# Transformer block with gated branches, feed-forward and Strassen-style down projection

A Trainium2 kernel in Tile, and a series of changes to it. Each change is traced through the code, then its result is given.

As a rule a weight piece is loaded into a `wraw` tile and split into a high part (`whi`, on ScalarE) and a remainder (`wlo`, on VectorE), and TensorE sums the products of the parts in PSUM. Three gated branches build `mac`, an output projection over `mh` and `ml` follows, and a loop over 44 feed-forward tiles fills `gh` and `gl`, eleven rows to a tile. The down projection runs two passes, `FIRST` and `SECOND`, one letter per step: `P` multiplies one row, `Q` and `Y` multiply a pair with seven products, and `K` in `SECOND` prepares weights for the final loop. For a `Y`, `weight_sums` has computed the weight combinations earlier, and they come from the DRAM tile `made`. In the down projection `fixed` chains the ScalarE and the VectorE work and `in_line` chains the matmuls in code order; other instructions are ordered by their data and by the slots of their tags.

## The inputs

The reference program's inputs, by name, type and shape:

~~~text
x: float32 [1, 256, 2048]
norm_mix_pre: float32 [1, 2048]
norm_mix_post: float32 [1, 2048]
norm_ffn_pre: float32 [1, 2048]
norm_ffn_post: float32 [1, 2048]
w_in: float32 [1, 2048, 12848]
conv_a_w: float32 [1, 31, 1024]
conv_a_b: float32 [1, 1024]
ln_a_g: float32 [1, 1024]
ln_a_b: float32 [1, 1024]
w_a_out: float32 [1, 1024, 2048]
ln_b_g: float32 [1, 1024]
ln_b_b: float32 [1, 1024]
sg_w: float32 [1, 8, 128, 128]
sg_b: float32 [1, 8, 128]
w_b_out: float32 [1, 1024, 2048]
cmp_pe_k: float32 [1, 32, 64]
cmp_w1_k: float32 [1, 32, 64, 256]
cmp_w2_k: float32 [1, 256, 64]
cmp_pe_v: float32 [1, 32, 64]
cmp_w1_v: float32 [1, 32, 64, 256]
cmp_w2_v: float32 [1, 256, 64]
w_c_out: float32 [1, 1024, 2048]
w_o: float32 [1, 2048, 2048]
w_up: float32 [1, 2048, 11264]
ffn_conv_w: float32 [1, 3, 11264]
ffn_conv_b: float32 [1, 11264]
w_down: float32 [1, 5632, 2048]
~~~

## The kernel

This version passes the check below. Parts that the changes do not touch are left out, as marked.

~~~python
from collections import deque
from contextlib import ExitStack
import concourse.bass as bass
import concourse.tile as tile
from concourse import mybir
from concourse._compat import with_exitstack
F32 = mybir.dt.float32
R = mybir.dt.float32r
AF = mybir.ActivationFunctionType
ALU = mybir.AluOpType
AX = mybir.AxisListType
PSUM = bass.MemoryType.PSUM
D = 2048
T = 256
KT = 16
FF = 5632
NFT = FF // 128
EPS = 1e-6
EARLY = [(0, 1), (2, 3), (4, 5), (6, 7), (8, 9), (11, 12), (13, 14), (15, 16), (17, 18), (19, 20)]
LATE = [(22, 23), (24, 25)]
PLAIN = [*range(26, 33), 10, 21, *range(33, NFT)]
PAIRS = EARLY + LATE
FIRST = "PPYPPYPLQPPYLYPPPPQPQQPPPYYPYPQPPP"
SECOND = "PPPRRRRYWPWYPWPYWQGQPYPQPYKPPKQPPYPPPBQQKK"
MADE = [(p, j) for p, steps in enumerate((FIRST, SECOND)) for j, c in enumerate(c for c in steps if c in "QY") if c == "Y"]
BA, BB, BC, BG = 2100, 2200, 2200, 2500
PR = 1000
WARM = [512] * 12 + [128] * 2
S1, S2, S3 = 6, 12, 14
TINY = 1e-30
NEG = -1e30
C_NMP, C_NFP, C_CW, C_CB, C_LG, C_LB, C_PK, C_PV, C_FW, C_FB = 0, 16, 32, 280, 288, 296, 304, 320, 336, 600
N_FP = 688
K_MK, K_CA, K_C1, K_BM, K_KM, K_RJ, K_ID, K_END = 0, 256, 288, 320, 448, 512, 516, 644
@with_exitstack
def block(ctx: ExitStack, tc: tile.TileContext, x, xf, fp, cst, rows, sgw, w1, w2, wf_a, wt_bv, wf_bu, wf_c,
          wt_vs, wf_q, wt_g, wt_p, wt_o, wf_up, wt_dn, wt_dq, out):
    nc = tc.nc
    V, S, PE, G = nc.vector, nc.scalar, nc.tensor, nc.gpsimd
    PZ = ctx.enter_context(tc.tile_pool(name="pz", bufs=1))
    P0 = ctx.enter_context(tc.tile_pool(name="p0", bufs=1))
    PH_ctx = ExitStack()
    PH = PH_ctx.enter_context(tc.tile_pool(name="ph", bufs=1, side="right"))
    PS = ctx.enter_context(tc.tile_pool(name="ps", bufs=4, space=PSUM))
    marks = set()
    PB = {}
    def banks(single, double):
        if PB:
            PB["ctx"].close()
        PB["ctx"] = ctx.enter_context(ExitStack())
        PB["pool"] = PB["ctx"].enter_context(tc.tile_pool(name=f"pb{single}{len(marks)}", bufs=single, space=PSUM))
        PB["double"] = double
    def bank(shape, name):
        return PB["pool"].tile(shape, F32, tag="bg", name=name)
    def two_banks(shape, name):
        return PB["pool"].tile(shape, F32, tag="bg2", bufs=PB["double"], name=name)
    def row(i0, n):
        return bass.AP(tensor=rows.tensor, offset=rows.offset + i0, ap=[[0, 128], [1, n]])
    bg = deque()
    debt = [0.0]
    def pump(ns):
        debt[0] = min(debt[0], 0.0) + ns if not bg else debt[0] + ns
        while bg and debt[0] > 0:
            try:
                debt[0] -= next(bg[0])
            except StopIteration:
                bg.popleft()
    uid = [0]
    behind = []
    def fetch(src, n):
        uid[0] += 1
        raw = P0.tile([128, 1024], F32, tag="wraw", bufs=5, name=f"wraw{uid[0]}")
        fetched[0] = nc.sync.dma_start(raw[:, :n], src).ins
        return raw
    fetched = [None]
    def rests(name):
        return P0.tile([128, 1152], R, tag="wlo", bufs=4, name=name)
    def spread(k):
        return k % 8 * 128 + (0, 16, 20)[(k > 0) + (k == KT - 1)]
    def split2(raw):
        hi = P0.tile([128, 1024], R, tag="whi", bufs=4, name="s" + raw.name)
        lo = rests("r" + raw.name)[:, 0:1024]
        for c in (slice(0, 512), slice(512, 1024)):
            with chained():
                a = S.activation(hi[:, c], raw[:, c], AF.Copy)
                v = V.tensor_sub(lo[:, c], raw[:, c], hi[:, c].bitcast(F32))
            chain[:] = [a.ins, v.ins]
        return hi, lo
    chain = []
    def chained():
        order = ExitStack()
        for ins in chain:
            order.enter_context(tc.issue_after(ins))
        return order
    def piece(src, n, into=None, first=None):
# ... lines 96 to 99 left out
        else:
            hi = P0.tile([128, 1024], R, tag="whi", bufs=4, name=f"whi{uid[0]}")
# ... lines 102 to 114 left out
    def apart(lo, raw, hi, first, do=None):
        for a, b, to in ((0, 128, 0), (128, 1024, 144)) if first else ((0, 896, 16), (896, 1024, 916)):
            x = (lo[:, to:to + b - a], raw[:, a:b], hi[:, a:b].bitcast(F32))
            if do:
                do(V, V.tensor_sub, *x)
            else:
                V.tensor_sub(*x)
    def granule(src, feat=False):
        return [piece(src[:, a:a + 1024], 1024, first=not a if feat else None) for a in (0, 1024)]
    def ftile(src, mov):
        hs = granule(src, True)
        ps = PS.tile([128, 2, T], F32, tag="acc", name=f"ps{uid[0]}")
        mm_f(ps, hs, mov)
        return ps
    def mm_f(ps, ws, mov):
        for run in lumps(ps, ws, mov):
            run()
    def lumps(ps, ws, mov, t=None):
        ts = slice(0, T) if t is None else slice(t * 128, t * 128 + 128)
        n = 8 * len(ws)
        m = 8 if n > 8 else 7
        def h(ks):
            for k in ks:
                c = (k % 8) * 128
                ins = PE.matmul(ps[:, :, ts], lhsT=ws[k // 8][0][:, c:c + 128], rhs=mov[:, k, :, ts],
                                start=(k == 0 and not t), stop=(k == n - 1), skip_group_check=t is not None).ins
            return ins
        def l(ks):
            for k in ks:
                c = spread(k)
                ins = PE.matmul(ps[:, 1, ts], lhsT=ws[k // 8][1][:, c:c + 128], rhs=mov[:, k, 0, ts], start=False,
                                stop=False, skip_group_check=True).ins
            return ins
        return [lambda: h(range(m)), lambda: l(range(n)), lambda: h(range(m, n))]
    pe_last = [None]
    def in_line(work, *args):
        with tc.issue_after(pe_last[0]):
            pe_last[0] = work(*args)
    def mm_t(ps, xh, xl, hi, lo, first, last):
        PE.matmul(ps, lhsT=xh, rhs=hi, start=first, stop=False)
        PE.matmul(ps, lhsT=xh, rhs=lo, start=False, stop=False)
        return PE.matmul(ps, lhsT=xl, rhs=hi, start=False, stop=last).ins
    def until(name):
        while name not in marks:
            try:
                debt[0] -= next(bg[0])
            except StopIteration:
                bg.popleft()
    def mark(name):
        marks.add(name)
        yield 0
    T1 = {}
    def fsum(ps, dst, scale=1.0, rb=None):
        t1 = T1["pool"].tile([128, T], F32, tag="q", bufs=T1["bufs"], name=f"t1_{uid[0]}")
        with tc.high_priority(offset=int(PR)):
            S.activation(t1, ps[:, 1], AF.Copy)
            V.tensor_add(t1 if rb is not None else dst, ps[:, 0], t1)
            if rb is not None:
                V.scalar_tensor_tensor(dst, t1, scale, rb, op0=ALU.mult, op1=ALU.mult)
    act_last = [None]
    def rsqrt(pool, var, n, nm):
        if n == T:
            y, t = q1("rsy" + nm), q1("rst" + nm)
        else:
            y = pool.tile([128, n], F32, tag=f"rs_y{n}", bufs=2, name="rsy" + nm)
            t = pool.tile([128, n], F32, tag=f"rs_t{n}", bufs=2, name="rst" + nm)
        act_last[0] = S.activation(y, var, AF.Sqrt).ins
        V.reciprocal(y, y)
        V.tensor_mul(t, y, y)
        V.scalar_tensor_tensor(t, t, -0.5, var, op0=ALU.mult, op1=ALU.mult)
        V.scalar_tensor_tensor(y, t, 1.5, y, op0=ALU.add, op1=ALU.mult)
        return y
    fps = PZ.tile([128, N_FP], F32, name="fps")
    idn = PH.tile([128, 128], F32, name="idn")
    P1c = ExitStack()
    P1 = P1c.enter_context(tc.tile_pool(name="p1", bufs=1))
    T1["pool"], T1["bufs"] = P1, 12
    def q1(name, shape=(128, T)):
        return P1.tile(list(shape), F32, tag="q", bufs=12, name=name)
    def s16(pool, shape, dt, name):
        return pool.tile(shape, dt, tag="s16", bufs=1 if pool is P0 else 3, name=name)
    def s8(shape, dt, name):
        return P1.tile(shape, dt, tag="s8", bufs=4, name=name)
    xt = s16(P1, [128, KT, T], F32, "xt")
    raws = []
    def xin(a, b, queue=nc.sync):
        with ExitStack() as after:
            if a >= 4:
                after.enter_context(tc.issue_after(fetched[0]))
            fetched[0] = queue.dma_start(xt[:, a:b], xf[:, a:b]).ins
    xin(0, 1, S)
    S.dma_start(fps[:, 0:C_CW], fp[:, 0:C_CW])
    xin(1, 2, S)
    raws.append(fetch(wt_bv[0, :, 0:512], 512))
# ... lines 209 to 214 left out
    warm = PZ.tile([128, 1], F32, name="warm")
# ... lines 216 to 219 left out
    wz = P1.tile([128, 512], mybir.dt.bfloat16, tag="q", bufs=12, name="wz")
    G.memset(wz, 1.0)
    wp0 = PS.tile([128, 512], F32, tag="acc", name="warm0")
    for n in WARM:
        PE.matmul(wp0[:, 0:n], lhsT=wz[:, 0:128], rhs=wz[:, 0:n], start=True, stop=True)
    cs = P1.tile([128, K_END - 128], F32, name="cs")
    ones = P1.tile([128, 128], F32, name="ones")
    G.memset(ones, 1.0 / 1024)
    def diag(r, nm):
        dg = q1(f"dg{nm}", (128, 128)) if nm[0] == "h" else small(f"dg{nm}", (128, 128))
        return dg, V.tensor_scalar(dg, ident, r, None, op0=ALU.mult).ins
    def norm1(parts, nm, n=1):
        v = PZ.tile([128, n], F32, tag=f"ssv{n}", bufs=4, name="ssv" + nm)
        V.reduce_sum(v, parts, axis=AX.X)
        variance[0] = V.tensor_scalar(v, v, 1.0 / D, EPS, op0=ALU.mult, op1=ALU.add).ins
        return rsqrt(PZ, v, n, nm)
    variance = [None]
    junk = P0.tile([128, 512], mybir.dt.bfloat16, name="junk")
    hT = PH.tile([128, KT, 2, T], R, tag="hT", name="hT")
    PH.tile([128, 120], F32, name="fill")
    def enter(k):
        w = fps[:, C_NMP + k:C_NMP + k + 1]
        with chained():
            a = S.activation(hT[:, k, 0], xt[:, k], AF.Copy, scale=w)
            v = V.scalar_tensor_tensor(hT[:, k, 1], xt[:, k], w, hT[:, k, 0].bitcast(F32), op0=ALU.mult,
                                       op1=ALU.subtract)
        chain[:] = [a.ins, v.ins]
    sq = s8([128, 4, T], F32, "sq")
    def square(k):
        i = k % 3 + 1 if k else 0
        with chained():
            a = S.activation(sq[:, i], xt[:, k], AF.Square)
            if k:
                v = V.tensor_add(sq[:, 0], sq[:, 0], sq[:, i])
                chain[:] = [a.ins, v.ins]
# ... lines 255 to 257 left out
    rh = P1.tile([128, 2], F32, name="rh")
# ... lines 259 to 263 left out
    def tables(i):
        if i == 0:
            nc.sync.dma_start(fps[:, C_CW:], fp[:, C_CW:])
            G.tensor_scalar(fps[:, C_CW:C_CB], fps[:, C_CW:C_CB], 0.5, None, op0=ALU.mult)
        elif i == 1:
            nc.sync.dma_start(cs, cst[:, 0:K_END - 128])
        elif i == 2:
            nc.sync.dma_start(rgb.rearrange("p a n -> p (a n)"), row(4096, 2048))
        elif i == 4:
            nc.sync.dma_start(rsg[:, 0], sgw)
            for g in range(8):
                G.affine_select(rsg[:, 0, g], rsg[:, 0, g], pattern=[[1, 128]], compare_op=ALU.is_ge, fill=0.0,
                                base=0, channel_multiplier=-1)
        elif i == 5:
            nc.sync.dma_start(rsg[:, 1].rearrange("p g t -> p (g t)"), row(6144, 1024))
    def rms_sum():
        ssp = bank([128, 2], "ssp")
        for t in range(2):
            in_line(lambda: PE.matmul(ssp[:, t:t + 1], lhsT=sq[:, 0, t * 128:t * 128 + 128], rhs=ones[:, 0:1],
                                      start=True, stop=True).ins)
        with tc.high_priority(offset=int(PR)):
            v = PZ.tile([128, 2], F32, tag="ssv2", bufs=4, name="ssvx")
            V.tensor_scalar(v, ssp, 1024.0 / D, EPS, op0=ALU.mult, op1=ALU.add)
            r0 = rsqrt(PZ, v, 2, "x")
            V.tensor_scalar(rh, r0, 0.5, None, op0=ALU.mult)
            return r0, [diag(r0[:, t:t + 1], f"h{t}")[0] for t in range(2)]
    def rms_all(dgs):
        rbp = bank([128, T], "rbp")
        for t in range(2):
            in_line(lambda: PE.matmul(rbp[:, t * 128:t * 128 + 128], lhsT=ones, rhs=dgs[t], start=True, stop=True).ins)
        with tc.high_priority(offset=int(PR)):
            S.activation(rb, rbp, AF.Copy, scale=1024.0)
# ... lines 296 to 299 left out
    pv = {(cb, t): PS.tile([128, 512], F32, tag="acc", name=f"pv{cb}_{t}") for cb in range(2) for t in range(2)}
# ... lines 301 to 340 left out
    def gelus(cb):
        for t in range(2):
            with tc.high_priority(offset=int(PR)):
                S.activation(vb[:, t, cb * 512:cb * 512 + 512], pv[cb, t], AF.Gelu, scale=r0[:, t:t + 1])
# ... lines 345 to 352 left out
    def lnb_gen():
        mv = P1.tile([128, 2, 2], F32, name="mv")
        st = P1.tile([128, 2, 2, 6], F32, name="bst")
# ... lines 356 to 360 left out
        var = P1.tile([128, 2], F32, name="bvar")
# ... lines 362 to 378 left out
    def conv_gen(i):
        js = (2 * i, 2 * i + 1)
        def w(j, k):
            return fps[:, C_CW + j * 31 + k:C_CW + j * 31 + k + 1]
        for j in js:
            S.activation(ca[:, j], hb[:, j, 30:286], AF.Identity, bias=fps[:, C_CB + j:C_CB + j + 1],
                         scale=w(j, 30))
        for k in range(30):
            for j in js:
                V.scalar_tensor_tensor(ca[:, j], hb[:, j, k:k + T], w(j, k), ca[:, j], op0=ALU.mult,
                                       op1=ALU.add)
                yield 400
    def lna_gen():
        def total(acc, nm):
            ps = bank([128, T], "lnp" + nm)
            PE.matmul(ps, lhsT=ones, rhs=acc, start=True, stop=True)
            return ps
# ... lines 396 to 431 left out
    BUDGET = BA
# ... lines 433 to 447 left out
    BUDGET = BB
    ub = s8([128, 8, T], F32, "ub")
    Bt_box = {}
    def sg_gen(gi):
        ps = bank([128, 2, 128], f"psg{gi}")
        for t in range(2):
# ... lines 454 to 475 left out
    BUDGET = BC
# ... lines 477 to 481 left out
    kcb = P1.tile([128, 2, 32], F32, name="kcb")
    vbd = P1.tile([128, 2, 4, 128], F32, name="vbd")
# ... lines 484 to 506 left out
    def cmp_gen(kv):
# ... lines 508 to 528 left out
        hid = P1.tile([128, 2, 64], F32, tag="hid", bufs=2, name=f"hid{kv}")
        for h in range(2):
            th = P1.tile([128, 64], F32, tag="hth", bufs=2, name=f"hth{kv}{h}")
# ... lines 532 to 556 left out
    sel = P1.tile([128, 64], F32, name="sel")
# ... lines 558 to 569 left out
    gsg = P1.tile([128, 2, 48], F32, name="gsg")
    pvs = [[PS.tile([128, 304 if b == 0 else 256], F32, tag="acc", name=f"pvs{t}{b}") for b in range(2)]
# ... lines 572 to 595 left out
    def cmp_attn(qt):
# ... lines 597 to 603 left out
        m = P1.tile([128, 16], F32, tag="cm", name=f"cm{qt}")
        def bc(a):
            return a[:, None, :].to_broadcast([128, 16, 16])
        def bi(a):
            return a[:, :, None].to_broadcast([128, 16, 16])
        V.tensor_add(e, psf, bc(cs[:, K_CA + qt * 16:K_CA + qt * 16 + 16]))
# ... lines 610 to 629 left out
    def in_turns(work):
        last = None
        for out, lhsT, rhs, start, stop in work:
            with ExitStack() as order:
                if last is not None:
                    order.enter_context(tc.issue_after(last))
                last = PE.matmul(out, lhsT=lhsT, rhs=rhs, start=start, stop=stop, skip_group_check=True).ins
    half = [slice(0, 64), slice(64, 128)]
    class Unit:
        def __init__(self, qt, gg, br):
            self.at = qt, gg, br
            self.nm = f"{qt}{gg}{br}"
        def scores(self):
# ... lines 643 to 649 left out
            m = self.m = P1.tile([128, 2, 8], F32, tag="am", bufs=2, name="am" + self.nm)
# ... lines 651 to 707 left out
    def attn():
        units = [Unit(qt, gg, br) for qt in range(2) for gg in range(2) for br in range(2)]
        yield from units[0].scores()
        for n, u in enumerate(units):
            if n + 1 < len(units):
                yield from units[n + 1].scores()
            yield from u.weights()
            if u.at[2] == 0:
                O = bank([128, 4, 128], "O" + u.nm)
            yield from u.values(O)
    for qt in range(2):
        bg.append(cmp_attn(qt))
    def alloc_C():
        Ct_box["t"] = s16(P1, [128, 8, 2, T], R, "Ct")
        Ct_box["ep"] = s16(P1, [128, 2, 2, 4, T], F32, "ep")
        banks(2, 1)
        yield 0
    def single():
        banks(4, 0)
        yield 0
    bg.append(alloc_C())
    bg.append(attn())
    bg.append(single())
    bg.append(mark("C"))
    BUDGET = BG
    mac = s16(P0, [128, 2, D], F32, "mac")
    mix = {}
    made = tc.dram_tile([max(len(MADE), 1), 128, 2560], F32, name="made")
    def after(x):
        y = now[0][:, 0:2].bitcast(F32)[:, 0:1] if now[0] is junk else now[0][:, 0:1].bitcast(F32)
        V.tensor_copy(x[:, 0:1], y)
    def weight_sums(quads, room):
        for n in quads:
            p, j = MADE[n]
            y = room(n)
            L, U = slice(0, 512), slice(512, 1024)
            b, a, t = y[:, 0:1024], y[:, 1024:2048], y[:, 2048:2560]
            for x in (b, a):
                after(x)
            G.dma_start(b, wt_dq[p, j][:, 0:1024])
            G.dma_start(a, wt_dq[p, j][:, 1024:])
            yield
            yield
            after(t)
            V.tensor_sub(t, b[:, L], a[:, U])
            G.dma_start(made[n, :, 1024:1536], t)
            yield
            V.tensor_sub(a[:, U], a[:, U], a[:, L])
            G.dma_start(made[n, :, 0:1024], a)
            yield
            V.tensor_sub(b[:, L], b[:, L], a[:, U])
            yield
            V.tensor_sub(b[:, U], b[:, U], b[:, L])
            G.dma_start(made[n, :, 1536:], b)
            yield
            yield
    MIXER = min(len(MADE), 6)
    making, now = weight_sums(range(MIXER), lambda n: P1.tile([128, 2560], F32, tag="wsum", name=f"wsum{n}")), [None]
    def branch(bi, act_of):
        for cb in range(4):
            pg = [PS.tile([128, 512], F32, tag="acc", name=f"pg{bi}{cb}{t}") for t in range(2)]
            for q in range(4):
                hs = granule(wt_g[(bi * 4 + cb) * 4 + q])
                for k in range(4 * q, 4 * q + 4):
                    hi, lo = hs[(k % 4) // 2]
                    c = slice((k % 2) * 512, (k % 2) * 512 + 512)
                    for t in range(2):
                        ts = slice(t * 128, t * 128 + 128)
                        mm_t(pg[t], hT[:, k, 0, ts], hT[:, k, 1, ts], hi[:, c], lo[:, c], k == 0, k == KT - 1)
                now[0] = hs[1][1]
                if bi >= 1:
                    next(making, None)
                if q < 3:
                    pump(BUDGET)
            tgs = {}
            for t in range(2):
                for a in range(2):
                    tgs[t, a] = q1(f"mg{bi}{cb}{t}{a}")
                    with tc.high_priority(offset=int(PR)):
                        S.activation(tgs[t, a], pg[t][:, a * 256:a * 256 + 256], AF.Tanh, scale=rh[:, t:t + 1])
            marks.add("gates")
            pump(BUDGET)
            py = [PS.tile([128, 512], F32, tag="acc", name=f"py{bi}{cb}{t}") for t in range(2)]
            for q in range(2):
                hs = granule(wt_p[(bi * 4 + cb) * 2 + q])
                if cb == 0 and q == 0:
                    until("BAC"[bi])
                    if bi == 2:
                        mix["h"] = s16(P1, [128, KT, T], R, "mh")
                        mix["l"] = s16(P1, [128, KT, T], R, "ml")
                act = act_of()
                for k in range(4 * q, 4 * q + 4):
                    hi, lo = hs[(k % 4) // 2]
                    c = slice((k % 2) * 512, (k % 2) * 512 + 512)
                    for t in range(2):
                        ts = slice(t * 128, t * 128 + 128)
                        mm_t(py[t], act[:, k, 0, ts], act[:, k, 1, ts], hi[:, c], lo[:, c], k == 0, k == 7)
                now[0] = hs[1][1]
                if bi >= 1:
                    next(making, None)
                if q == 0:
                    pump(BUDGET)
            for t in range(2):
                for a in range(2):
                    cc = slice(cb * 512 + a * 256, cb * 512 + a * 256 + 256)
                    y = mac[:, t, cc] if bi == 0 else tgs[t, a]
                    with tc.high_priority(offset=int(PR)):
                        V.scalar_tensor_tensor(y, tgs[t, a], 1.0, py[t][:, a * 256:a * 256 + 256], op0=ALU.add,
                                               op1=ALU.mult)
                        if bi:
                            V.tensor_add(mac[:, t, cc], mac[:, t, cc], y)
            if bi == 2:
                bg.append(mix_gen(cb))
            pump(BUDGET)
    def mix_gen(cb):
        for k in range(4 * cb, 4 * cb + 4):
            pt = bank([128, T], f"pm{k}")
            for t in range(2):
                PE.transpose(pt[:, t * 128:t * 128 + 128], mac[:, t, k * 128:k * 128 + 128], ident)
            S.activation(mix["h"][:, k], pt, AF.Copy, scale=0.5)
            V.scalar_tensor_tensor(mix["l"][:, k], pt, 0.5, mix["h"][:, k].bitcast(F32), op0=ALU.mult,
                                   op1=ALU.subtract)
            yield 500
    branch(0, lambda: Bt_box["t"])
    branch(1, lambda: At)
    until("A")
    branch(2, lambda: Ct_box["t"])
    for _ in making:
        pass
    mh, ml = mix["h"], mix["l"]
# ... lines 838 to 843 left out
    ss1 = [PZ.tile([128, 4], F32, tag="ss4", bufs=3, name=f"ss1{t}") for t in range(2)]
    ss2 = PZ.tile([128, 2, 8], F32, tag="ss8", name="ss2")[:, :, 0:4]
    po = {}
    def wo(cb, p):
        return wt_o[cb * 4 + p // 2][:, (p % 2) * 1024:(p % 2) * 1024 + 1024]
    def mm_o(cb, t, p, hl, halves=(0, 1)):
        if p == 0 and 0 in halves:
            po[cb, t] = PS.tile([128, 512], F32, tag="acc", name=f"po{cb}_{t}")
        ts = slice(t * 128, t * 128 + 128)
        for i in halves:
            k = 2 * p + i
            last = mm_t(po[cb, t], mh[:, k, ts], ml[:, k, ts], hl[0][:, i * 512:i * 512 + 512],
                        hl[1][:, i * 512:i * 512 + 512], k == 0, k == KT - 1)
        return last
    def done_o(cb, t):
        cc = slice(cb * 512, cb * 512 + 512)
        S.activation(junk, po[cb, t], AF.Square, accum_out=ss1[t][:, cb:cb + 1])
        if cb < 3:
            V.tensor_mul(y1[:, t, cc], po[cb, t], rw[:, cc])
# ... lines 863 to 871 left out
    def fixed(eng, op, *args, **kw):
        with ExitStack() as order:
            order.enter_context(tc.high_priority())
            for ins in seq.get(eng, ()):
                order.enter_context(tc.issue_after(ins))
            seq[eng] = [op(*args, **kw).ins]
    def order_of(last):
        seq[V] = seq[S] = list(last)
# ... lines 880 to 892 left out
    HELD = [(2, 5), (2, 6), (2, 7)] + [(3, p) for p in range(8)]
# ... lines 894 to 904 left out
    h2k = PH.tile([128, 4, 2, 1024], R, tag="hT", name="h2k")
# ... lines 906 to 915 left out
    for n, (cb, p) in enumerate(HELD):
        for i in range(2):
# ... lines 918 to 921 left out
            if (n, i) == (3, 1):
                h2 = PH.tile([128, KT, 2, T], R, tag="hT", name="h2T")
# ... lines 924 to 938 left out
    pu2 = [PS.tile([128, 2, T], F32, tag="acc", name=f"pu{f}") for f in range(2)]
    def up_hi(f, ks, t):
        ts = slice(t * 128, t * 128 + 128)
        for k in ks:
            ins = PE.matmul(pu2[f][:, :, ts], lhsT=ws2[f][k // 8][0][:, k % 8 * 128:k % 8 * 128 + 128],
                            rhs=h2[:, k, :, ts], start=(k == 0 and t == 0), stop=(k == KT - 1 and t == 1),
                            skip_group_check=True).ins
        return ins
    def up_lo(f, ks):
        for k in ks:
            ins = PE.matmul(pu2[f][:, 1], lhsT=ws2[f][k // 8][1][:, spread(k):spread(k) + 128],
                            rhs=h2[:, k, 0], start=False, stop=False, skip_group_check=True).ins
        return ins
    def residual(c):
        cc = slice(c * 512, c * 512 + 512)
        fixed(V, V.scalar_tensor_tensor, y1[:, 1, cc], y1[:, 1, cc], r1, x2[:, 1, cc], op0=ALU.mult, op1=ALU.add)
    v1 = PZ.tile([128, 1], F32, tag="ssv1", bufs=4, name="ssvo1")
    r1 = PZ.tile([128, 1], F32, tag="rs_y1", bufs=2, name="rsyo1")
    t1 = PZ.tile([128, 1], F32, tag="rs_t1", bufs=2, name="rsto1")
# ... lines 958 to 960 left out
    hi, lo = P0.tile([128, 1024], R, tag="whi", bufs=4, name="whilast"), rests("wlolast")
# ... lines 962 to 967 left out
    quarter = [range(4 * c, 4 * c + 4) for c in range(4)]
    in_line(up_hi, 0, range(KT), 0)
    in_line(up_hi, 1, range(12), 0)
    for c in range(4):
# ... lines 972 to 976 left out
        if c == 0:
            residual(2)
            fixed(V, V.tensor_mul, y1[:, 1, 1536:], po[3, 1], rw[:, 1536:])
            in_line(up_hi, 1, range(12, KT), 0)
        elif c == 1:
            residual(3)
            apart(lo, raw, hi, False, fixed)
# ... lines 984 to 991 left out
    P2 = ctx.enter_context(tc.tile_pool(name="p2", bufs=1))
    P2b_ctx = ExitStack()
    sums_of = [P2.tile([128, 2, 5, 3, 128], R, name="se")]
    early = [P2.tile([128, 11 * T], F32, tag=tag, bufs=4, name="made" + tag) for tag in ("gh", "gl")]
    gh = [P2.tile([128, 11, T], R, tag="gh", bufs=4, name=f"gh{i}") for i in range(4)]
    gl = [P2.tile([128, 11, T], R, tag="gl", bufs=4, name=f"gl{i}") for i in range(4)]
    P2b = P2b_ctx.enter_context(tc.tile_pool(name="p2b", bufs=1))
    T1["pool"], T1["bufs"] = P2b, 2
    def small(name, shape=(128, T), dt=F32):
        return P2b.tile(list(shape), dt, tag="fa", bufs=5, name=name)
    rb2 = junk.bitcast(F32)
    now[0] = junk
    ones2 = small("ones2", (128, 128))
    G.memset(ones2, 1.0)
    raw = [fetch(wf_up[2][:, a:a + 1024], 1024) for a in (0, 1024)]
    hs = []
    for i in range(2):
        hi, lo = P0.tile([128, 1024], R, tag="whi", bufs=4, name=f"whif2{i}"), rests(f"wlof2{i}")
# ... lines 1010 to 1012 left out
    with ExitStack() as order:
        order.enter_context(tc.high_priority())
        for ins in seq[V] + seq[S]:
            order.enter_context(tc.issue_after(ins))
        junk3 = small("junk3", (128, 512), mybir.dt.bfloat16)
        for t in range(2):
            for c in range(4):
# ... lines 1020 to 1023 left out
                else:
                    S.activation(junk, xc, AF.Square, accum_out=ss2[:, t, c:c + 1])
        r2 = norm1(ss2, "f", 2)
    kept_y = tc.dram_tile([128, 2, D], F32, name="kept_y")
    for t in range(2):
        G.dma_start(kept_y[:, t], y1[:, t])
    sums_of.append(s16(P0, [128, 2, 5, 3, 128], R, "se2"))
    def sums_at(j):
        return sums_of[j // 5][:, 0, j % 5], sums_of[j // 5][:, 1, j % 5]
    making = [weight_sums(range(MIXER + x, len(MADE), 2), lambda n: early[(n - MIXER) % 2]) for x in range(2)]
    pu2.append(PS.tile([128, 2, T], F32, tag="acc", name="pu2"))
    for run in lumps(pu2[2], hs, h2):
# ... lines 1036 to 1043 left out
    def g2(k, ts):
        return gh[k // 11][:, k % 11, ts], gl[k // 11][:, k % 11, ts]
    def loose(eng, op, *args, **kw):
        return op(*args, **kw)
    def sums(st, a0, a1, k0, dst, do=loose):
        h, l = g2(k0, H2)
        do(V, V.tensor_add, st[:, 1], a0[:, H2], a1[:, H2])
        do(V, V.tensor_sub, st[:, 2], st[:, 1], a0[:, H1])
        do(V, V.tensor_sub, st[:, 3], a1[:, H1], st[:, 2])
        do(S, S.activation, dst[0], st[:, 1:4], AF.Copy)
        do(V, V.tensor_sub, st[:, 0], a0[:, H1], a0[:, H2])
        do(S, S.activation, h, st[:, 0], AF.Copy)
        do(V, V.tensor_sub, dst[1], st[:, 1:4], dst[0].bitcast(F32))
        do(V, V.tensor_sub, l, st[:, 0], h.bitcast(F32))
    for i in range(NFT):
        acc = []
        if i == 31:
            for steps in making:
                for _ in steps:
                    pass
        for v in range(2):
            f = 2 * i + v
            if (2 * i + v) % 3 == 0:
                for steps in making:
                    next(steps, None)
            with tc.issue_after(pe_last[0]):
                pu = pu2[f] if f < 3 else ftile(wf_up[f], h2)
            s = P2b.tile([128, T], F32, tag="fs", bufs=2, name=f"fs{f}")
            fsum(pu, s, rb=rb2)
            now[0] = s
            a = small(f"fa{f}")
            w = [fps[:, C_FW + f * 3 + k:C_FW + f * 3 + k + 1] for k in range(3)]
            S.activation(a, s, AF.Identity, bias=fps[:, C_FB + f:C_FB + f + 1], scale=w[2])
            V.scalar_tensor_tensor(a[:, 1:T], s[:, 0:T - 1], w[1], a[:, 1:T], op0=ALU.mult, op1=ALU.add)
            V.scalar_tensor_tensor(a[:, 2:T], s[:, 0:T - 2], w[0], a[:, 2:T], op0=ALU.mult, op1=ALU.add)
            acc.append(a)
        S.activation(acc[0], acc[0], AF.Silu)
        V.tensor_mul(acc[0], acc[0], acc[1])
        ts = H1 if i in [k for k, _ in EARLY] else slice(0, T)
        h, l = g2(i, ts)
        S.activation(h, acc[0][:, ts], AF.Copy)
        V.tensor_sub(l, acc[0][:, ts], h.bitcast(F32))
        for j, (k0, k1) in enumerate(EARLY):
            if i == k0:
                first = acc[0]
            elif i == k1:
                st = P2b.tile([128, 4, 128], F32, tag="st", name=f"st{j}")
                sums(st, first, acc[0], k0, sums_at(j))
    P2b_ctx.close()
    PH_ctx.close()
    P2c = ctx.enter_context(tc.tile_pool(name="p2c", bufs=1))
    P2d = ctx.enter_context(tc.tile_pool(name="p2d", bufs=1, side="right"))
    res = P2d.tile([128, 2, D], F32, name="res")
    gain = P2d.tile([128, 1024], F32, name="gain")
    sums_of.append(P2c.tile([128, 2, len(LATE), 3, 128], R, name="sl"))
    ss3 = PZ.tile([128, 2, 8], F32, tag="ss8", name="ss3")
    G.memset(ss3, 0.0)
    nc.sync.dma_start(gain, row(2048, 1024))
    order_of(())
    def high(hi, x):
        fixed(S, S.activation, hi, x, AF.Copy)
    def rest(lo, x, hi):
        fixed(V, V.tensor_sub, lo, x, hi.bitcast(F32))
    def cycle(makers):
        n = [0]
        def take(name, *args):
            n[0] += 1
            return makers[(n[0] - 1) % len(makers)](name, *args)
        return take
    def spare(x):
        return lambda name, dt=R: P2d.tile([128, 1024], dt, tag=f"y{x}", name=name)
    def extra(x):
        return lambda name, dt=R: P2c.tile([128, 1024], dt, tag=f"x{x}", name=name)
    def tagged(tag, bufs, dtype):
        return [lambda name, dt=dtype: P0.tile([128, 1024], dt, tag=tag, bufs=bufs, name=name)] * bufs
    raws_of = cycle(tagged("wraw", 5, F32) + [spare(1)])
    whi = cycle(tagged("whi", 4, R) + [spare(0)])
    wlo = cycle([lambda name, dt=R: rests(name)[:, 0:1024]] * 4)
    scratch = cycle([extra(0)])
    count = [0]
    def load(src, n=1024):
        count[0] += 1
        to = raws_of(f"u{count[0]}", F32)
        nc.sync.dma_start(to[:, :n], src)
        return to
    def split(x, into=None):
        hi, lo = into or (whi(f"h{count[0]}"), wlo(f"l{count[0]}"))
        high(hi, x)
        rest(lo, x, hi)
        return hi, lo
    def weights(src, into=None):
        return split(load(src), into)
    def fourth(tag):
        return P2c.tile([128, 512], R, tag=tag, name=f"{tag}_{count[0]}")
    class Pair:
        def __init__(self, p):
            self.p = p
            main = [PS.tile([128, 512], F32, tag="acc", name=f"pd{p}a{i}") for i in range(4)]
            side = [bank([128, 512], f"pd{p}b{i}") for i in range(4)]
            if not p:
                main, side = side, main
            self.c = [main[0:2], main[2:4]]
            self.p1, self.p5, self.p6, self.p7 = side
            self.begun, self.left = set(), {}
        def mm(self, bank, a, w, last=False):
            first = id(bank) not in self.begun
            self.begun.add(id(bank))
            for j, (x, y) in enumerate(((0, 0), (0, 1), (1, 0))):
                ins = PE.matmul(bank, lhsT=a[x], rhs=w[y], start=first and j == 0, stop=last and j == 2).ins
            return ins
        def plain(self, i):
            hi, lo = weights(wt_dn[self.p, i])
            for n in range(2):
                c = slice(n * 512, n * 512 + 512)
                for t in range(2):
                    in_line(self.mm, self.c[t][n], g2(PLAIN[i], (H1, H2)[t]), (hi[:, c], lo[:, c]),
                            self.p == 0 and i == len(PLAIN) - 1)
        def quad(self, j):
            if (self.p, j) in MADE:
                m = made[MADE.index((self.p, j))]
                b, a, t = (weights(x) for x in (wt_dq[self.p, j][:, 0:1024], m[:, 0:1024], m[:, 1024:2048]))
                return self.seven(j, b, a, t, split(load(m[:, 2048:], 512)[:, 0:512], (fourth("h4"), fourth("l4"))))
            b, a = (load(wt_dq[self.p, j][:, x:x + 1024]) for x in (0, 1024))
            L, U = slice(0, 512), slice(512, 1024)
            t = scratch(f"t{self.p}{j}", F32)
            (hb, lb), (ha, la), (ht, lt) = ((whi(f"h{x}{self.p}{j}"), wlo(f"l{x}{self.p}{j}")) for x in "bat")
            h4, l4 = fourth("h4"), fourth("l4")
            high(hb, b)
            fixed(V, V.tensor_sub, t[:, L], b[:, L], a[:, U])
            fixed(V, V.tensor_sub, a[:, U], a[:, U], a[:, L])
            high(ha, a)
            rest(lb, b, hb)
            fixed(V, V.tensor_sub, t[:, U], b[:, L], a[:, U])
            high(ht, t)
            rest(la, a, ha)
            fixed(V, V.tensor_sub, b[:, U], b[:, U], t[:, U])
            high(h4, b[:, U])
            rest(lt, t, ht)
            rest(l4, b[:, U], h4)
            self.seven(j, (hb, lb), (ha, la), (ht, lt), (h4, l4))
        def seven(self, j, b, a, t, f):
            k0, k1 = PAIRS[j]
            last = j == len(PAIRS) - 1
            L, U = slice(0, 512), slice(512, 1024)
            sh, sl = sums_at(j)
            s1, s2, s4 = ((sh[:, i], sl[:, i]) for i in range(3))
            for bank_, act, (h, l), c in (
                    (self.c[0][1], s4, b, L), (self.c[0][0], g2(k1, H1), b, U),
                    (self.p1, g2(k0, H1), a, L), (self.p5, s1, a, U),
                    (self.p7, g2(k0, H2), t, L), (self.p6, s2, t, U),
                    (self.c[1][0], g2(k1, H2), f, L)):
                side = any(bank_ is x for x in (self.p1, self.p5, self.p6, self.p7))
                in_line(self.mm, bank_, act, (h[:, c], l[:, c]), last and side)
        def at(self, t, n):
            x = (2 * self.p + n) * 512
            return res[:, t, x:x + 512]
        def combine(self):
            fixed(S, S.activation, self.at(0, 0), self.p1, AF.Copy)
            fixed(V, V.tensor_add, self.at(1, 0), self.p6, self.at(0, 0))
            fixed(V, V.tensor_add, self.at(0, 1), self.p5, self.at(1, 0))
            fixed(V, V.tensor_add, self.at(1, 1), self.p7, self.at(0, 1))
            fixed(V, V.tensor_add, self.at(1, 0), self.p7, self.at(1, 0))
        def result(self, t, n, do):
            r, col = self.at(t, n), 2 * self.p + n
            do(V, V.tensor_add, r, self.c[t][n], r)
            do(S, S.activation, junk, r, AF.Square, accum_out=ss3[:, t, col:col + 1])
        def result2(self, t, n):
            r, col, ps = self.at(t, n), 2 * self.p + n, self.c[t][n]
            a, b = slice(0, 256), slice(256, 512)
            V.tensor_add(r[:, a], ps[:, a], r[:, a])
            S.activation(junk[:, a], r[:, a], AF.Square, accum_out=ss3[:, t, col:col + 1])
            V.tensor_add(r[:, b], ps[:, b], r[:, b])
            V.scalar_tensor_tensor(junk[:, b], r[:, b], 1.0, r[:, b], op0=ALU.mult, op1=ALU.mult,
                                   accum_out=ss3[:, t, col + 1:col + 2])
        def weigh(self, t, n, do=loose):
            do(V, V.tensor_mul, self.at(t, n), self.at(t, n), gain[:, n * 512:n * 512 + 512])
    def late(j):
        k0, k1 = LATE[j]
        tmp = scratch(f"sums{j}", F32)
        a = tmp[:, 0:512].rearrange("p (k t) -> p k t", k=2)
        gi, gk = divmod(k0, 11)
        fixed(V, V.tensor_add, a, gh[gi][:, gk:gk + 2].bitcast(F32), gl[gi][:, gk:gk + 2].bitcast(F32))
        sums(tmp[:, 512:].rearrange("p (s t) -> p s t", s=4), a[:, 0], a[:, 1], k0, sums_at(len(EARLY) + j), fixed)
    def keep():
        n = len(kept)
        into = None
        if n < SECOND.count("K") - 2:
            kt = P2.tile([128, 11, T], R, tag=("gh", "gl")[n % 2], bufs=4, name=f"kept{n}")
            into = [kt[:, 4 * x:4 * x + 4].rearrange("p b c -> p (b c)") for x in range(2)]
        k = SECOND.count("P") + n
        kept.append((PLAIN[k], weights(wt_dn[1, k], into)))
    first, kept = Pair(0), []
    i = j = n = 0
    for c in FIRST:
        if c == "P":
            first.plain(i)
            i += 1
        elif c == "L":
            late(n)
            n += 1
        else:
            first.quad(j)
            j += 1
    first.combine()
    second = Pair(1)
    i = j = n = 0
    for c in SECOND:
        if c == "P":
            second.plain(i)
            i += 1
        elif c == "R":
            first.result(n // 2, n % 2, fixed)
            n += 1
        elif c == "W":
            first.weigh((n - 4) // 2, n % 2, fixed)
            n += 1
        elif c == "G":
            nc.sync.dma_start(gain, row(3072, 1024))
        elif c == "B":
            yb = s16(P0, [128, 2, D], F32, "yb")
            for t in range(2):
                G.dma_start(yb[:, t], kept_y[:, t])
        elif c == "K":
            keep()
        else:
# ... lines 1269 to 1271 left out
    P2d.tile([128, 120], F32, name="fill2")
    for t in range(2):
        for n in range(2):
            c = slice(n * 512, n * 512 + 512)
            for k, (hi, lo) in kept:
                in_line(second.mm, second.c[t][n], g2(k, (H1, H2)[t]), (hi[:, c], lo[:, c]), k == PLAIN[-1])
            if n:
                S.activation(warm, ss3[:, 0, 2:3], AF.Sqrt)
# ... lines 1280 to 1299 left out
    def feat(w, cols):
        k = w.shape[0] // 128
        w = w[:, cols].reshape(k, 128, -1, 128)
        return c(w.transpose(2, 1, 0, 3)).reshape(w.shape[2], 128, k * 128)
    def tok(w, cols):
        k = w.shape[0] // 512
        w = w[:, cols].reshape(k, 4, 128, -1, 512)
        return c(w.transpose(3, 0, 2, 1, 4)).reshape(w.shape[3] * k, 128, 2048)
    def pm(a, n):
        a = a.reshape(-1, n, 128)
        return a.transpose(2, 1, 0).reshape(128, -1)
# ... lines 1311 to 1326 left out
    def halves(a):
        a = a.reshape(16, 2, 64, *a.shape[2:])
        return c(a.swapaxes(0, 1).swapaxes(1, 2)).reshape(128, 16, *a.shape[3:])
# ... lines 1330 to 1334 left out
    def paired(a):
        return a[..., up_cols]
# ... lines 1337 to 1368 left out
def kernel(**inputs):
# ... lines 1370 to 1375 left out
    for name, a in lay.items():
        arrays[f"in_{name}_dram"] = a
        args.append(nc.dram_tensor(f"in_{name}_dram", a.shape, mybir.dt.from_np(a.dtype), kind="ExternalInput").ap())
    args.append(nc.dram_tensor("out_0_dram", (2, 128, D), F32, kind="ExternalOutput").ap())
# ... lines 1380 to 1384 left out
~~~

## The check

Each version is built for the chip and then run in the instruction-level simulator with its race detector on. The run must end, and the outputs must be finite and agree with the reference within bounds. A version can fail by a data race (a PSUM bank conflict among them), a semaphore race, a deadlock, NaN or inf, wrong values, a read of memory that it has not written, or a refusal by the build. The simulator fills memory that was never written with NaN and refuses most reads of bytes that still belong to an earlier tile. Tile gives a tile its slot at its first write; tiles of one tag take their slots in the order in which the code first writes them, while other ready work may be reordered; a deadlock over slots is found when the kernel is built.

## Change 1, to the kernel above

~~~diff
--- before.py
+++ after.py
@@ -20,8 +20,8 @@
 LATE = [(22, 23), (24, 25)]
 PLAIN = [*range(26, 33), 10, 21, *range(33, NFT)]
 PAIRS = EARLY + LATE
-FIRST = "PPYPPYPLQPPYLYPPPPQPQQPPPYYPYPQPPP"
-SECOND = "PPPRRRRYWPWYPWPYWQGQPYPQPYKPPKQPPYPPPBQQKK"
+FIRST = "PPPYPLYPQPPLYPQPPYPQPYPQPPYPQPYPPP"
+SECOND = "PPPRRRRWYPWYPWPYWYGPQYPYPKYPPKYPKYPKBPQYKK"
 MADE = [(p, j) for p, steps in enumerate((FIRST, SECOND)) for j, c in enumerate(c for c in steps if c in "QY") if c == "Y"]
 BA, BB, BC, BG = 2100, 2200, 2200, 2500
 PR = 1000
@@ -184,8 +184,11 @@
         V.scalar_tensor_tensor(t, t, -0.5, var, op0=ALU.mult, op1=ALU.mult)
         V.scalar_tensor_tensor(y, t, 1.5, y, op0=ALU.add, op1=ALU.mult)
         return y
-    fps = PZ.tile([128, N_FP], F32, name="fps")
+    PZ.tile([128, 48], F32, name="fill1")
     idn = PH.tile([128, 128], F32, name="idn")
+    hT = PH.tile([128, KT, 2, T], R, tag="hT", name="hT")
+    fps = PH.tile([128, N_FP], F32, name="fps")
+    PH.tile([128, 72], F32, name="fill")
     P1c = ExitStack()
     P1 = P1c.enter_context(tc.tile_pool(name="p1", bufs=1))
     T1["pool"], T1["bufs"] = P1, 12
@@ -235,8 +238,6 @@
         return rsqrt(PZ, v, n, nm)
     variance = [None]
     junk = P0.tile([128, 512], mybir.dt.bfloat16, name="junk")
-    hT = PH.tile([128, KT, 2, T], R, tag="hT", name="hT")
-    PH.tile([128, 120], F32, name="fill")
     def enter(k):
         w = fps[:, C_NMP + k:C_NMP + k + 1]
         with chained():
@@ -748,7 +749,6 @@
             G.dma_start(a, wt_dq[p, j][:, 1024:])
             yield
             yield
-            after(t)
             V.tensor_sub(t, b[:, L], a[:, U])
             G.dma_start(made[n, :, 1024:1536], t)
             yield
@@ -761,7 +761,7 @@
             G.dma_start(made[n, :, 1536:], b)
             yield
             yield
-    MIXER = min(len(MADE), 6)
+    MIXER = min(len(MADE), 8)
     making, now = weight_sums(range(MIXER), lambda n: P1.tile([128, 2560], F32, tag="wsum", name=f"wsum{n}")), [None]
     def branch(bi, act_of):
         for cb in range(4):
@@ -775,7 +775,8 @@
                         ts = slice(t * 128, t * 128 + 128)
                         mm_t(pg[t], hT[:, k, 0, ts], hT[:, k, 1, ts], hi[:, c], lo[:, c], k == 0, k == KT - 1)
                 now[0] = hs[1][1]
-                if bi >= 1:
+                if bi == 2:
+                    next(making, None)
                     next(making, None)
                 if q < 3:
                     pump(BUDGET)
@@ -803,7 +804,8 @@
                         ts = slice(t * 128, t * 128 + 128)
                         mm_t(py[t], act[:, k, 0, ts], act[:, k, 1, ts], hi[:, c], lo[:, c], k == 0, k == 7)
                 now[0] = hs[1][1]
-                if bi >= 1:
+                if bi == 2:
+                    next(making, None)
                     next(making, None)
                 if q == 0:
                     pump(BUDGET)
@@ -1063,7 +1065,7 @@
                     pass
         for v in range(2):
             f = 2 * i + v
-            if (2 * i + v) % 3 == 0:
+            if (2 * i + v) % 2 == 0:
                 for steps in making:
                     next(steps, None)
             with tc.issue_after(pe_last[0]):
@@ -1116,9 +1118,9 @@
         return lambda name, dt=R: P2c.tile([128, 1024], dt, tag=f"x{x}", name=name)
     def tagged(tag, bufs, dtype):
         return [lambda name, dt=dtype: P0.tile([128, 1024], dt, tag=tag, bufs=bufs, name=name)] * bufs
-    raws_of = cycle(tagged("wraw", 5, F32) + [spare(1)])
+    raws_of = cycle(tagged("wraw", 5, F32) + [spare(2)])
     whi = cycle(tagged("whi", 4, R) + [spare(0)])
-    wlo = cycle([lambda name, dt=R: rests(name)[:, 0:1024]] * 4)
+    wlo = cycle([lambda name, dt=R: rests(name)[:, 0:1024]] * 4 + [spare(1)])
     scratch = cycle([extra(0)])
     count = [0]
     def load(src, n=1024):
~~~

The change reorders `FIRST`, rewrites `SECOND`, moves `fps` from `PZ` to `PH`, drops `after(t)`, runs the `making` steps at other points and adds a spare weight buffer. Two things are to be checked: whether every read of `fps` comes before `PH_ctx.close()`, and whether each `kept` tile of `keep()` finds a `gh` or `gl` slot whose last reader precedes it in the `fixed` and `in_line` orders.

`fps` has 688 columns, and its last two fields start at `C_FW` = 336 and `C_FB` = 600. The loop `for i in range(NFT):` reads both, through `w` and through `bias=fps[:, C_FB + f:C_FB + f + 1]`. `PH_ctx.close()` follows that loop, so these reads come before it.

`SECOND` now has six `K`, so `if n < SECOND.count("K") - 2:` gives tiles to n = 0 to 3, and n = 0 and 2 use tag `gh`. Nine quads, j = 0 to 8, stand before the third `K`. Pair 9 is (19, 20), which lies in `gh[1]`, and its quad comes next. At that `K` the four slots belong to `kept0`, `gh[1]`, `gh[2]` (pairs (22, 23) and (24, 25) are still to come) and `gh[3]` (rows up to 43).

`fixed(S, S.activation, hi, x, AF.Copy)` writes `kept2` and puts every later split on ScalarE behind it. The write waits for quad 9's matmuls, these wait for their split weights, and the splits wait behind the write. The circle is closed: a deadlock.

Verdict: it deadlocks.

Result: the version deadlocked.

~~~text
DeadlockException: Deadlock detected!
Tile yb_14991 (needed by I-14992, InstDMACopy from kernel.py::1267) is waiting for a slot of tag 's16' of pool 'p0' (bufs=1); all of that tag's slots are held by se2_8119.
Tile u114_14994 (needed by I-14995, InstDMACopy from kernel.py::1129) is waiting for a slot of tag 'y2' of pool 'p2d' (bufs=1); all of that tag's slots are held by u108_14923.
Tile kept2_14918 (needed by I-14921, InstActivation from kernel.py::879) is waiting for a slot of tag 'gh' of pool 'p2' (bufs=4); all of that tag's slots are held by gh1_8071, gh2_8072, gh3_8073, kept0_14764.
Tile u113_14987 (needed by I-14988, InstDMACopy from kernel.py::1129) is waiting for a slot of tag 'wraw' of pool 'p0' (bufs=5); all of that tag's slots are held by u107_14919, u109_14929, u110_14935, u111_14941, u112_14968.
[cut]
~~~

## Change 2, to the kernel above

~~~diff
--- before.py
+++ after.py
@@ -17,11 +17,11 @@
 NFT = FF // 128
 EPS = 1e-6
 EARLY = [(0, 1), (2, 3), (4, 5), (6, 7), (8, 9), (11, 12), (13, 14), (15, 16), (17, 18), (19, 20)]
-LATE = [(22, 23), (24, 25)]
-PLAIN = [*range(26, 33), 10, 21, *range(33, NFT)]
+LATE = [(22, 23), (24, 25), (26, 27)]
+PLAIN = [*range(28, 33), 10, 21, *range(33, NFT)]
 PAIRS = EARLY + LATE
-FIRST = "PPYPPYPLQPPYLYPPPPQPQQPPPYYPYPQPPP"
-SECOND = "PPPRRRRYWPWYPWPYWQGQPYPQPYKPPKQPPYPPPBQQKK"
+FIRST = "PPPYPLYPQPLYPQPYPLYPQPYPQPYPQPYPPP"
+SECOND = "PPPRRRRWYWPWYWPYGYPYPYKPYKPYKYPKYPBYPYYKK"
 MADE = [(p, j) for p, steps in enumerate((FIRST, SECOND)) for j, c in enumerate(c for c in steps if c in "QY") if c == "Y"]
 BA, BB, BC, BG = 2100, 2200, 2200, 2500
 PR = 1000
@@ -733,9 +733,6 @@
     mac = s16(P0, [128, 2, D], F32, "mac")
     mix = {}
     made = tc.dram_tile([max(len(MADE), 1), 128, 2560], F32, name="made")
-    def after(x):
-        y = now[0][:, 0:2].bitcast(F32)[:, 0:1] if now[0] is junk else now[0][:, 0:1].bitcast(F32)
-        V.tensor_copy(x[:, 0:1], y)
     def weight_sums(quads, room):
         for n in quads:
             p, j = MADE[n]
@@ -743,12 +740,11 @@
             L, U = slice(0, 512), slice(512, 1024)
             b, a, t = y[:, 0:1024], y[:, 1024:2048], y[:, 2048:2560]
             for x in (b, a):
-                after(x)
+                V.tensor_copy(x[:, 0:1], now[0][:, 0:2].bitcast(F32)[:, 0:1] if now[0] is junk else now[0][:, 0:1].bitcast(F32))
             G.dma_start(b, wt_dq[p, j][:, 0:1024])
             G.dma_start(a, wt_dq[p, j][:, 1024:])
             yield
             yield
-            after(t)
             V.tensor_sub(t, b[:, L], a[:, U])
             G.dma_start(made[n, :, 1024:1536], t)
             yield
@@ -761,7 +757,7 @@
             G.dma_start(made[n, :, 1536:], b)
             yield
             yield
-    MIXER = min(len(MADE), 6)
+    MIXER = min(len(MADE), 8)
     making, now = weight_sums(range(MIXER), lambda n: P1.tile([128, 2560], F32, tag="wsum", name=f"wsum{n}")), [None]
     def branch(bi, act_of):
         for cb in range(4):
@@ -775,7 +771,8 @@
                         ts = slice(t * 128, t * 128 + 128)
                         mm_t(pg[t], hT[:, k, 0, ts], hT[:, k, 1, ts], hi[:, c], lo[:, c], k == 0, k == KT - 1)
                 now[0] = hs[1][1]
-                if bi >= 1:
+                if bi == 2:
+                    next(making, None)
                     next(making, None)
                 if q < 3:
                     pump(BUDGET)
@@ -803,7 +800,8 @@
                         ts = slice(t * 128, t * 128 + 128)
                         mm_t(py[t], act[:, k, 0, ts], act[:, k, 1, ts], hi[:, c], lo[:, c], k == 0, k == 7)
                 now[0] = hs[1][1]
-                if bi >= 1:
+                if bi == 2:
+                    next(making, None)
                     next(making, None)
                 if q == 0:
                     pump(BUDGET)
@@ -1116,8 +1114,8 @@
         return lambda name, dt=R: P2c.tile([128, 1024], dt, tag=f"x{x}", name=name)
     def tagged(tag, bufs, dtype):
         return [lambda name, dt=dtype: P0.tile([128, 1024], dt, tag=tag, bufs=bufs, name=name)] * bufs
-    raws_of = cycle(tagged("wraw", 5, F32) + [spare(1)])
-    whi = cycle(tagged("whi", 4, R) + [spare(0)])
+    raws_of = cycle(tagged("wraw", 5, F32) + [spare(0)])
+    whi = cycle(tagged("whi", 4, R))
     wlo = cycle([lambda name, dt=R: rests(name)[:, 0:1024]] * 4)
     scratch = cycle([extra(0)])
     count = [0]
~~~

The change adds a third `LATE` pair, rewrites `FIRST` and `SECOND`, inlines `after` without its call on `t`, moves the `making` steps into the last branch and removes one spare buffer. Two things are to be checked: whether `t` in `weight_sums` is written only when its bytes are free, and whether the `gh` and `gl` tiles that `keep()` replaces have no later reader in `SECOND`.

`t` is the slice `y[:, 2048:2560]` of the tile whose first write is the copy into `b`, so that copy takes the slot for all 2560 columns. `V.tensor_sub(t, b[:, L], a[:, U])` needs both loads, and an earlier reader of the same bytes, the store to `made[n, :, 1024:1536]`, is an access of the same tile (`early`) or of the slot's previous tile (`wsum`) and orders the new write. `t` is written only when free.

`SECOND` has six `K`, so `keep()` makes tiles for n = 0 to 3; `kept0` and `kept2` use tag `gh`. Eight quads, j = 0 to 7, precede the third `K`. Pairs 8 and 9, (17, 18) and (19, 20), still read `gh[1]`. `gh[2]` waits for rows 22 to 27, `gh[3]` for rows up to 43, and `kept0` for the final loop, so all four slots are taken.

`high` writes `kept2` through `fixed`, and each later ScalarE split stands behind that write. Quads 8 and 9 need such splits before their matmuls can release `gh[1]`. The write waits for the matmuls and the matmuls wait for the write: a deadlock.

Verdict: it deadlocks.

Result: the version deadlocked.

~~~text
DeadlockException: Deadlock detected!
Tile yb_15016 (needed by I-15017, InstDMACopy from kernel.py::1263) is waiting for a slot of tag 's16' of pool 'p0' (bufs=1); all of that tag's slots are held by se2_8118.
Tile kept2_14880 (needed by I-14883, InstActivation from kernel.py::875) is waiting for a slot of tag 'gh' of pool 'p2' (bufs=4); all of that tag's slots are held by gh1_8070, gh2_8071, gh3_8072, kept0_14744.
Tile u114_14971 (needed by I-14972, InstDMACopy from kernel.py::1125) is waiting for a slot of tag 'y0' of pool 'p2d' (bufs=1); all of that tag's slots are held by u108_14903.
Tile u110_14949 (needed by I-14950, InstDMACopy from kernel.py::1125) is waiting for a slot of tag 'wraw' of pool 'p0' (bufs=5); all of that tag's slots are held by u104_14881, u105_14885, u106_14891, u107_14897, u109_14930.
[cut]
~~~

## Change 3, to the kernel above

~~~diff
--- before.py
+++ after.py
@@ -17,11 +17,11 @@
 NFT = FF // 128
 EPS = 1e-6
 EARLY = [(0, 1), (2, 3), (4, 5), (6, 7), (8, 9), (11, 12), (13, 14), (15, 16), (17, 18), (19, 20)]
-LATE = [(22, 23), (24, 25)]
-PLAIN = [*range(26, 33), 10, 21, *range(33, NFT)]
+LATE = [(22, 23), (24, 25), (26, 27)]
+PLAIN = [*range(28, 33), 10, 21, *range(33, NFT)]
 PAIRS = EARLY + LATE
-FIRST = "PPYPPYPLQPPYLYPPPPQPQQPPPYYPYPQPPP"
-SECOND = "PPPRRRRYWPWYPWPYWQGQPYPQPYKPPKQPPYPPPBQQKK"
+FIRST = "PPPYPLYPQPLYPQPYPLYPQPYPQPYPQPYPPP"
+SECOND = "PPPRRRRWYWPWYWPYGYPYPYPYPYKPYKYKYPKBPYYKK"
 MADE = [(p, j) for p, steps in enumerate((FIRST, SECOND)) for j, c in enumerate(c for c in steps if c in "QY") if c == "Y"]
 BA, BB, BC, BG = 2100, 2200, 2200, 2500
 PR = 1000
@@ -733,9 +733,6 @@
     mac = s16(P0, [128, 2, D], F32, "mac")
     mix = {}
     made = tc.dram_tile([max(len(MADE), 1), 128, 2560], F32, name="made")
-    def after(x):
-        y = now[0][:, 0:2].bitcast(F32)[:, 0:1] if now[0] is junk else now[0][:, 0:1].bitcast(F32)
-        V.tensor_copy(x[:, 0:1], y)
     def weight_sums(quads, room):
         for n in quads:
             p, j = MADE[n]
@@ -743,12 +740,11 @@
             L, U = slice(0, 512), slice(512, 1024)
             b, a, t = y[:, 0:1024], y[:, 1024:2048], y[:, 2048:2560]
             for x in (b, a):
-                after(x)
+                V.tensor_copy(x[:, 0:1], now[0][:, 0:2].bitcast(F32)[:, 0:1] if now[0] is junk else now[0][:, 0:1].bitcast(F32))
             G.dma_start(b, wt_dq[p, j][:, 0:1024])
             G.dma_start(a, wt_dq[p, j][:, 1024:])
             yield
             yield
-            after(t)
             V.tensor_sub(t, b[:, L], a[:, U])
             G.dma_start(made[n, :, 1024:1536], t)
             yield
@@ -761,7 +757,7 @@
             G.dma_start(made[n, :, 1536:], b)
             yield
             yield
-    MIXER = min(len(MADE), 6)
+    MIXER = min(len(MADE), 8)
     making, now = weight_sums(range(MIXER), lambda n: P1.tile([128, 2560], F32, tag="wsum", name=f"wsum{n}")), [None]
     def branch(bi, act_of):
         for cb in range(4):
@@ -775,7 +771,7 @@
                         ts = slice(t * 128, t * 128 + 128)
                         mm_t(pg[t], hT[:, k, 0, ts], hT[:, k, 1, ts], hi[:, c], lo[:, c], k == 0, k == KT - 1)
                 now[0] = hs[1][1]
-                if bi >= 1:
+                if bi >= 0:
                     next(making, None)
                 if q < 3:
                     pump(BUDGET)
@@ -803,7 +799,8 @@
                         ts = slice(t * 128, t * 128 + 128)
                         mm_t(py[t], act[:, k, 0, ts], act[:, k, 1, ts], hi[:, c], lo[:, c], k == 0, k == 7)
                 now[0] = hs[1][1]
-                if bi >= 1:
+                if bi == 2:
+                    next(making, None)
                     next(making, None)
                 if q == 0:
                     pump(BUDGET)
@@ -1116,8 +1113,8 @@
         return lambda name, dt=R: P2c.tile([128, 1024], dt, tag=f"x{x}", name=name)
     def tagged(tag, bufs, dtype):
         return [lambda name, dt=dtype: P0.tile([128, 1024], dt, tag=tag, bufs=bufs, name=name)] * bufs
-    raws_of = cycle(tagged("wraw", 5, F32) + [spare(1)])
-    whi = cycle(tagged("whi", 4, R) + [spare(0)])
+    raws_of = cycle(tagged("wraw", 5, F32) + [spare(0)])
+    whi = cycle(tagged("whi", 4, R))
     wlo = cycle([lambda name, dt=R: rests(name)[:, 0:1024]] * 4)
     scratch = cycle([extra(0)])
     count = [0]
~~~

The change adds a third `LATE` pair, rewrites `FIRST` and `SECOND`, inlines `after` without its call on `t`, starts `making` in branch 0 and removes one spare buffer. Two things are to be checked: whether the `gh` and `gl` tiles that `keep()` replaces have no later reader in `SECOND`, and whether the `wsum` tiles can take their `P1` slot as early as branch 0.

`SECOND` has six `K`, so n = 0 to 3 get tiles, two of tag `gh` and two of `gl`. Before the first `K` stand eight quads and nine `P`, which cover pairs 0 to 4 and row 10 (`PLAIN[5]`), all the readers of `gh[0]` and `gl[0]`. Before the third `K` stand ten quads; pairs 5 to 9 and row 21 (`PLAIN[6]`) are the readers of `gh[1]` and `gl[1]`. `kept0` and `kept1` take the first two slots, `kept2` and `kept3` the next two, and no later letter reads the replaced tiles. `gh[2]` keeps rows 22 to 27 and `gh[3]` the last rows.

Tag `wsum` has one slot of `P1`, and only `weight_sums` uses it, so it is empty in branch 0. `now[0] = hs[1][1]` stands just above the first `next(making, None)`, so the copy reads a live tile. Eight rows make 56 yields against 48 gate steps and 16 in branch 2. A new `wsum` waits only for the previous row's stores, which need that row's loads and subtractions and no later weight piece.

Verdict: it passes the check.

Result: the version passed the check.

## Change 4, on top of change 3

~~~diff
--- before.py
+++ after.py
@@ -17,11 +17,11 @@
 NFT = FF // 128
 EPS = 1e-6
 EARLY = [(0, 1), (2, 3), (4, 5), (6, 7), (8, 9), (11, 12), (13, 14), (15, 16), (17, 18), (19, 20)]
-LATE = [(22, 23), (24, 25), (26, 27)]
-PLAIN = [*range(28, 33), 10, 21, *range(33, NFT)]
+LATE = []
+PLAIN = [*range(22, 33), 10, 21, *range(33, NFT)]
 PAIRS = EARLY + LATE
-FIRST = "PPPYPLYPQPLYPQPYPLYPQPYPQPYPQPYPPP"
-SECOND = "PPPRRRRWYWPWYWPYGYPYPYPYPYKPYKYKYPKBPYYKK"
+FIRST = "PPPYPPQPPYPPPQPPYPPQPPYPPQPPYPPQPP"
+SECOND = "PPPRRRRWPYWPPQWPWPYGPPQPPYPPQKPYKPQKPYKBPQKK"
 MADE = [(p, j) for p, steps in enumerate((FIRST, SECOND)) for j, c in enumerate(c for c in steps if c in "QY") if c == "Y"]
 BA, BB, BC, BG = 2100, 2200, 2200, 2500
 PR = 1000
@@ -771,7 +771,8 @@
                         ts = slice(t * 128, t * 128 + 128)
                         mm_t(pg[t], hT[:, k, 0, ts], hT[:, k, 1, ts], hi[:, c], lo[:, c], k == 0, k == KT - 1)
                 now[0] = hs[1][1]
-                if bi >= 0:
+                if bi == 2:
+                    next(making, None)
                     next(making, None)
                 if q < 3:
                     pump(BUDGET)
@@ -1092,7 +1093,6 @@
     P2d = ctx.enter_context(tc.tile_pool(name="p2d", bufs=1, side="right"))
     res = P2d.tile([128, 2, D], F32, name="res")
     gain = P2d.tile([128, 1024], F32, name="gain")
-    sums_of.append(P2c.tile([128, 2, len(LATE), 3, 128], R, name="sl"))
     ss3 = PZ.tile([128, 2, 8], F32, tag="ss8", name="ss3")
     G.memset(ss3, 0.0)
     nc.sync.dma_start(gain, row(2048, 1024))
@@ -1113,10 +1113,10 @@
         return lambda name, dt=R: P2c.tile([128, 1024], dt, tag=f"x{x}", name=name)
     def tagged(tag, bufs, dtype):
         return [lambda name, dt=dtype: P0.tile([128, 1024], dt, tag=tag, bufs=bufs, name=name)] * bufs
-    raws_of = cycle(tagged("wraw", 5, F32) + [spare(0)])
-    whi = cycle(tagged("whi", 4, R))
-    wlo = cycle([lambda name, dt=R: rests(name)[:, 0:1024]] * 4)
-    scratch = cycle([extra(0)])
+    raws_of = cycle(tagged("wraw", 5, F32) + [spare(2)])
+    whi = cycle(tagged("whi", 4, R) + [spare(0)])
+    wlo = cycle([lambda name, dt=R: rests(name)[:, 0:1024]] * 4 + [spare(1)])
+    scratch = cycle([extra(0)] + [extra(1)])
     count = [0]
     def load(src, n=1024):
         count[0] += 1
~~~

The change empties `LATE`, returns its tiles to `PLAIN`, rewrites `FIRST` and `SECOND`, moves the `making` steps into branch 2 and adds spare and scratch buffers. Two things are to be checked: whether `yb` can wait for the last read of `se2` without blocking that read, and whether each `kept` tile finds a `gh` or `gl` slot whose readers all precede it.

`yb` is the fifth tile of the one-slot tag `s16` in `P0`, after `hb`, `mac`, `y1` and `se2`. `B` stands before the tenth quad, and j = 9 reads `sums_of[1]`, which is `se2`. The transfer `G.dma_start(yb[:, t], kept_y[:, t])` therefore waits on the GpSimd queue for that quad. The quad loads through `nc.sync.dma_start`, splits on ScalarE and VectorE through `fixed`, and multiplies through `in_line`; none of these uses the GpSimd queue or touches `yb`. The read of `se2` goes ahead, and then the slot is free.

`LATE` is empty, so rows 22 to 32 are `PLAIN[0]` to `PLAIN[10]`, and `gh[2]` and `gl[2]` have no quad as reader. Before the first `K` stand fourteen `P` and six quads. They finish `PLAIN[0]` to `PLAIN[13]`, row 10 among them, and pairs 0 to 5, so tiles 0 and 2 of both tags have no reader left. Six `K` give four kept tiles: `kept0` and `kept2` take two `gh` slots, `kept1` and `kept3` two `gl` slots. At the third `K`, `gh[1]` still waits for pairs 8 and 9 and `gh[3]` for rows 36 to 43.

Verdict: it passes the check.

Result: the version passed the check.

## Change 5, to the kernel above

~~~diff
--- before.py
+++ after.py
@@ -20,8 +20,8 @@
 LATE = [(22, 23), (24, 25)]
 PLAIN = [*range(26, 33), 10, 21, *range(33, NFT)]
 PAIRS = EARLY + LATE
-FIRST = "PPYPPYPLQPPYLYPPPPQPQQPPPYYPYPQPPP"
-SECOND = "PPPRRRRYWPWYPWPYWQGQPYPQPYKPPKQPPYPPPBQQKK"
+FIRST = "PPYPPPYLYPPYLYPPPPYPYYPPPYYPYPYPPP"
+SECOND = "PPPRRRRYWPWYPYWPYWGYPYPYPYKPPKYPPYPPPBYYKK"
 MADE = [(p, j) for p, steps in enumerate((FIRST, SECOND)) for j, c in enumerate(c for c in steps if c in "QY") if c == "Y"]
 BA, BB, BC, BG = 2100, 2200, 2200, 2500
 PR = 1000
~~~

The change rewrites `FIRST` and `SECOND` so that every quad is a `Y`, with its weight sums computed ahead into `made`, and shifts some steps. Two things are to be checked: whether the longer drain of `making` at `i == 31` releases the `early` tiles before `gh[3]` and `gl[3]` need their slots, and whether every row of `made` is written before `quad` loads it.

Tag `gh` has four slots for `early[0]` and then `gh[0]` to `gh[3]`; `gh[3]` is first written at `i` = 33 and needs the slot of `early[0]`. `MADE` has 24 entries and `MIXER` is 6, so 18 rows remain, nine per generator at seven yields each, 63 steps. The steps at `f` = 0, 3, …, 60 make 21, and `if i == 31:` emits the other 42, before `gh[3]` in the code. Their copies read `now[0]`, the `s` of `f` = 61, and the rest uses only `wt_dq`, `made` and the `early` tile. Nothing there waits for a later `f`, so the slot comes free; `gl` with `early[1]` behaves likewise by the same counts.

`range(6, 24, 2)` and `range(7, 24, 2)` cover rows 6 to 23, and the branches' generator covers 0 to 5. Each row stores columns 0 to 1024, 1024 to 1536 and 1536 to 2560 before `quad` loads it, and the tile's access history orders the loads.

In `SECOND` eight quads and nine `P` precede the first `K`, so `gh[0]` and `gl[0]` have no reader left, and ten quads precede `B`, so `se2` is free.

Verdict: it passes the check.

Result: the version passed the check.

## Change 6, on top of change 4

~~~diff
--- before.py
+++ after.py
@@ -771,8 +771,7 @@
                         ts = slice(t * 128, t * 128 + 128)
                         mm_t(pg[t], hT[:, k, 0, ts], hT[:, k, 1, ts], hi[:, c], lo[:, c], k == 0, k == KT - 1)
                 now[0] = hs[1][1]
-                if bi == 2:
-                    next(making, None)
+                if bi >= 0:
                     next(making, None)
                 if q < 3:
                     pump(BUDGET)
@@ -1214,13 +1213,6 @@
                                    accum_out=ss3[:, t, col + 1:col + 2])
         def weigh(self, t, n, do=loose):
             do(V, V.tensor_mul, self.at(t, n), self.at(t, n), gain[:, n * 512:n * 512 + 512])
-    def late(j):
-        k0, k1 = LATE[j]
-        tmp = scratch(f"sums{j}", F32)
-        a = tmp[:, 0:512].rearrange("p (k t) -> p k t", k=2)
-        gi, gk = divmod(k0, 11)
-        fixed(V, V.tensor_add, a, gh[gi][:, gk:gk + 2].bitcast(F32), gl[gi][:, gk:gk + 2].bitcast(F32))
-        sums(tmp[:, 512:].rearrange("p (s t) -> p s t", s=4), a[:, 0], a[:, 1], k0, sums_at(len(EARLY) + j), fixed)
     def keep():
         n = len(kept)
         into = None
@@ -1235,9 +1227,6 @@
         if c == "P":
             first.plain(i)
             i += 1
-        elif c == "L":
-            late(n)
-            n += 1
         else:
             first.quad(j)
             j += 1
~~~

The change takes one `making` step after each gate granule of all branches, instead of two in branch 2 only, and deletes `late` with its `L` case. Two things are to be checked: whether no step of `FIRST` still depends on `late`, and whether `weight_sums` can take its `wsum` slot and read a live `now[0]` from branch 0 onward.

`FIRST` holds 24 `P`, five `Y` and five `Q`, and no `L`. The loop sends `P` to `plain` and the other ten letters to `first.quad(j)` with j = 0 to 9. `PAIRS` equals `EARLY`, ten pairs, and `sums_at(j)` for these reads `sums_of[0]` and `sums_of[1]`, which the feed-forward loop fills. No step needs `late`.

Tag `wsum` has one slot in `P1`, used by `weight_sums` alone, so row 0 finds it empty in branch 0. `now[0] = hs[1][1]` stands directly above the step, and the copy is a reader of that `wlo` tile, so its slot stays held until the copy has run. The copy for row n + 1 waits for the three stores of row n, which depend on that row's own loads and subtractions. None of them needs a later weight piece, so the held `wlo` slot always comes back.

`MADE` has ten entries and `MIXER` is 8, which makes 56 yields. Sixteen gate steps per branch give 48, and branch 2 adds two for each of its eight `wt_p` granules, 64 in all, so every mixer row is stored.

Verdict: it passes the check.

Result: the version passed the check.
